# A change to a kernel

A Trainium2 kernel in raw Bass. Each change is traced through the code before it is run; then its result is given, and at the end why.

## The inputs

From the reference program:

~~~python
D_MODEL = 1024
BATCH = 1
SEQ = 512
DEPTH = 2
HEAD_DIM = 64
N_HEADS = 16
DIL_WINDOWS = (128, 512, 2048)
DIL_RATES = (1, 4, 16)
N_DIL = 3
N_KV_HEADS = 2
CMP_STRIDE = 16
CMP_LEN = 32
CMP_HIDDEN = 128
SEL_BLOCK = 64
N_SELECT = 16
SLIDE_WINDOW = 512
D_FF = 2816
Q_BLOCK = 128
ROPE_THETA = 10000.0
EPS = 1e-6
DEPTH_2 = 1
D_MIX = D_MODEL
D_LRU = D_MIX // 2
D_CONV = D_MIX - D_LRU
LRU_HEADS = 8
LRU_HEAD_DIM = D_LRU // LRU_HEADS
LRU_CONV_WIDTH = 4
LRU_C = 8.0
LRU_A_MIN = 0.9
LRU_A_MAX = 0.999
CONV_GROUPS = 8
CONV_GROUP_DIM = D_CONV // CONV_GROUPS
CONF_KERNEL = 31
PEER_HEADS = 8
PEER_N_KEYS = 128
PEER_N_EXPERTS = PEER_N_KEYS ** 2
PEER_D_QUERY = 256
PEER_HALF = PEER_D_QUERY // 2
PEER_TOPK = 16
PEER_BLOCK = 128
_drawn_inputs = setup_inputs
def setup_inputs(seed=0):
    out = dict(first_inputs(seed))
    for name, value in second_inputs(seed + 1).items():
        if name != "x":
            out[name + "_2"] = value
    return out
def setup_inputs(seed=0):
    import zlib
    import numpy as np
    out = dict(_drawn_inputs(seed))
    spreads = {}
    factors = {'a_q_gain': 6.881,
     'a_k_gain': 7.149,
     'kv_norm_g': 4.644,
     'kv_k_gain': 8.0,
     'b_q_gain': 8.0,
     'lru_b_rg_2': 36.591,
     'lru_b_ig_2': 7.661,
     'conf_norm_g_2': 13.964,
     'conf_norm_b_2': 15.289,
     'beta_lru_2': 17.473,
     'beta_conv_2': 18.682,
     'ffn_norm_g_2': 15.642,
     'final_norm_g_2': 8.694,
     'mix_norm_g_2': 2.744}
    for name, (base, spread) in spreads.items():
        noise = np.random.default_rng([zlib.crc32(name.encode()), seed]).standard_normal(out[name].shape)
        drawn = base * np.exp(spread * noise) if base else spread * noise
        out[name] = __import__('jax').numpy.asarray(drawn.astype(out[name].dtype))
    for name, factor in factors.items():
        out[name] = (out[name] * factor).astype(out[name].dtype)
    return out
~~~

## The kernel

This version passes the check below. Parts that the changes do not touch are left out, as marked.

~~~python
import concourse.bass as bass
import numpy as np
from concourse import mybir
from contextlib import ExitStack
F32 = mybir.dt.float32
F32R = mybir.dt.float32r
BF16 = mybir.dt.bfloat16
U32 = mybir.dt.uint32
ALU = mybir.AluOpType
ACT = mybir.ActivationFunctionType
AX = mybir.AxisListType
P = 128
T = 512
D = 1024
KT = D // P
# ... lines 16 to 22 left out
NB = T // P
# ... lines 24 to 39 left out
def scratch(k, ctx, name, shape, dt=F32):
    k.made += 1
    return ctx.enter_context(k.nc.sbuf_tensor(f"{name}_{k.made}", shape, dt))
def signals(k, ctx, prefix, names):
    made = {n: ctx.enter_context(k.nc.semaphore(prefix + n)) for n in names}
    ctx.callback(lambda: [k.nc.gpsimd.sem_clear(sem) for sem in made.values()])
    return made
# ... lines 47 to 63 left out
def split_hi(k, i, c):
    if isinstance(i, int) and i * 2 + c >= N_SLABS:
        return
    k.nc.scalar.wait_ge(k.raw_in[c % 2], 16 * (i + c // 2 + 1))
    k.nc.scalar.wait_ge(k.slab_used, 2 * i + c + 1)
    k.nc.scalar.activation(k.whi[:, c % 2, :], k.raw[:, c % 2, :], ACT.Copy).then_inc(k.hi_in, 1)
def split_lo(k, i, c):
# ... lines 71 to 74 left out
    nc.vector.tensor_tensor(k.wlo[:, c % 2, :], k.raw[:, c % 2, :], k.whi[:, c % 2, :].bitcast(F32),
                            ALU.subtract).then_inc(k.raw_free, 1)
def slab_ready(k, i, c):
    k.nc.tensor.wait_ge(k.raw_free, 2 * i + c + 3)
def mm3(k, out, slot, col, rhs_hi, rhs_lo, start, stop, m=P):
    mm = k.nc.tensor.matmul
    hi, lo = k.whi[:, slot, col:col + m], k.wlo[:, slot, col:col + m]
    mm(out, hi, rhs_hi, start=start, stop=False)
    mm(out, hi, rhs_lo, start=False, stop=False)
    return mm(out, lo, rhs_hi, start=False, stop=stop)
def mm3_moving(k, out, x_hi, x_lo, slot, col, n, start, stop):
    mm = k.nc.tensor.matmul
    hi, lo = k.whi[:, slot, col:col + n], k.wlo[:, slot, col:col + n]
    mm(out, x_hi, hi, start=start, stop=False)
    mm(out, x_hi, lo, start=False, stop=False)
    return mm(out, x_lo, hi, start=False, stop=stop)
def col(k, name, j=0, n=1):
    return k.cols[:, COL[name] + j:COL[name] + j + n]
ADA_RING = 4
class Ada:
    def __init__(self, k, ctx, base, ring=ADA_RING):
        self.ring, self.k, self.base = ring, k, base
        made = scratch(k, ctx, "ada_ring", [P, ring, D])
        self.slots = [made[:, j, :] for j in range(ring)]
        self.c = bank(k, 5, D)
        self.s = signals(k, ctx, "ada_", ("c", "used", "read", "cols"))
        self.slot_in = k.mini_in if base else k.init_in
        self.loaded = max(0, base - 2) * 2
# ... lines 103 to 107 left out
    def load(self, eng, d, i, m):
        eng.wait_ge(self.s["used"], 16 * i + m + 1)
# ... lines 110 to 113 left out
    def credit(self, ve):
        ve.sem_inc(self.s["used"], self.ring)
    def add(self, i, m):
        k, ve = self.k, self.k.nc.vector
        ve.wait_ge(self.slot_in[m % self.ring], 16 * (4 * i + self.loaded + m // self.ring + 1))
        slot = self.slots[m % self.ring]
        ve.scalar_tensor_tensor(slot, slot, 1.0, self.c, ALU.mult, ALU.mult,
                                accum_out=k.mod[:, bass.ds(16 * i + m + 8 * self.base, 1)]).then_inc(self.s["used"], 1)
    def columns(self, i, half):
        k, ve = self.k, self.k.nc.vector
        ve.wait_ge(self.s["used"], 16 * i + 8 * half + 8 + self.ring)
        at = bass.ds(16 * i + 8 * (half + self.base), KT)
        ve.tensor_tensor(k.mod[:, at], k.mod[:, at],
                         k.cols[:, bass.ds(16 * i + 8 * (half + self.base) + COL["b_ada"], KT)], ALU.add)\
            .then_inc(self.s["read"], 1)
    def gains(self, groups):
        k, ve = self.k, self.k.nc.vector
        ve.wait_ge(self.s["read"], groups)
        for g in range(self.base, self.base + groups):
            m = k.mod[:, 8 * g:8 * g + 8]
            if g in (9, 10):
                if g == 10:
                    ins = ve.scalar_tensor_tensor(k.gain[:, 48:56], m, 1.0, col(k, "kv_g", 0, 8), ALU.add, ALU.mult)
# ... lines 137 to 140 left out
            if kind == 1:
                ins = ve.scalar_tensor_tensor(k.gain[:, at:at + 8], m, 1.0, col(k, "norm_g", at, 8), ALU.add, ALU.mult)
# ... lines 143 to 145 left out
def stage_init(k, d):
    nc = k.nc
    with ExitStack() as ctx:
        par_in, const, ones = signals(k, ctx, "init_", ("par_in", "const", "ones")).values()
# ... lines 150 to 153 left out
        def _(sp):
# ... lines 155 to 158 left out
            sp.sem_inc(k.n["h"], KT)
# ... lines 160 to 176 left out
        def _(pe):
            pe.sem_inc(k.slab_used, 2)
            pe.wait_ge(ones, 1)
# ... lines 180 to 182 left out
        def _(ve):
            ve.sem_inc(k.raw_free, 2)
            ada.credit(ve)
            nc.vector.memset(k.eps[:], EPS)
            nc.vector.memset(k.ones[:], 1.0).then_inc(ones, 1)
# ... lines 188 to 201 left out
SUM_BANK = 7
def norm_square(k, act, n, t, ring, total=None):
    act.wait_ge(k.n["h"], KT * k.norms + n + 1)
    if total is None:
        if n > 1:
            act.wait_ge(k.n["summed"], KT * k.norms + n - 1)
    elif n > 2:
        act.wait_ge(k.n["summed"], KT * k.norms + n - 2)
    k.nc.scalar.activation(total if total is not None and n == 0 else ring[:, n % 2, :], k.h[:, t, :], ACT.Square)\
        .then_inc(k.n["sq"], 1)
def norm_add(k, ve, n, ring, total):
    ve.wait_ge(k.n["sq"], KT * k.norms + n + 1)
    if n > 1:
        ve.wait_ge(k.n["summed"], KT * k.norms + n - 1)
    k.nc.vector.tensor_tensor(total, total, ring[:, n % 2, :], ALU.add).then_inc(k.n["summed"], 1)
def unread_products(k, b, x, w, count):
    for _ in range(count):
        k.nc.tensor.matmul(bank(k, b), x, w, start=True, stop=True)
def norm_total(k, pe, total, rb=SUM_BANK):
    x, w = k.xh[:, 0, 0:P], k.xl[:, 0, :]
    pe.wait_ge(k.n["h"], KT * k.norms + 2)
    unread_products(k, 0, x, w, 7)
    pe.wait_ge(k.n["summed"], KT * k.norms + KT - 1)
    for b in range(NB):
        last = k.nc.tensor.matmul(bank(k, SUM_BANK, 1, b), total[:, b * P:(b + 1) * P], k.ones[:, 0:1],
                                  start=b == 0, stop=b == NB - 1)
    last.then_inc(k.n["summed"], 1)
    unread_products(k, 0, x, w, 3)
    norm_spread(k, pe, rb, k.norms + 1)
def norm_sum(k, pe, n, ring):
    pe.wait_ge(k.n["sq"], KT * k.norms + n + 1)
    for b in range(NB):
        last = k.nc.tensor.matmul(bank(k, SUM_BANK, 1, b), ring[:, n % 2, b * P:(b + 1) * P], k.ones[:, 0:1],
                                  start=n == 0 and b == 0, stop=n == KT - 1 and b == NB - 1)
    last.then_inc(k.n["summed"], 1)
def norm_warm(k, act):
    k.nc.scalar.activation(k.r4[:, 2, 0:1], k.ident[:, 0:1], ACT.Sqrt)
def norm_std(k, act):
    act.wait_ge(k.n["summed"], KT * k.norms + KT)
    k.nc.scalar.activation(k.r4[:, 0, :], bank(k, SUM_BANK, NB), ACT.Sqrt, scale=1.0 / D, bias=k.eps[:, 0:1])\
        .then_inc(k.n["std"], 1)
def norm_start(k, pe, f):
    pe.wait_ge(k.hi_in, f + 1)
    unread_products(k, 4, k.whi[:, f % 2, 0:P], k.whi[:, f % 2, 0:T], 5)
def norm_rinv(k, ve):
    V = k.nc.vector
    ve.wait_ge(k.n["std"], k.norms + 1)
    V.reciprocal(k.r4[:, 1, :], k.r4[:, 0, :]).then_inc(k.n["r4"], 1)
def norm_spread(k, pe, rb, norms):
    pe.wait_ge(k.n["r4"], norms)
    for b in range(NB):
# ... lines 253 to 286 stand in the diff
    mm = k.nc.tensor.matmul
    pe.wait_ge(k.n["hi"], KT * k.heads + t + 1)
    for out, c in zip(outs, cols):
        mm(out, k.whi[:, slot, c:c + P], k.xh[:, t, :], start=t == 0, stop=False)
        mm(out, k.wlo[:, slot, c:c + P], k.xh[:, t, :], start=False, stop=False)
    norm_tile(k, pe, t)
    for out, c in zip(outs, cols):
        last = mm(out, k.whi[:, slot, c:c + P], k.xl[:, t, :], start=False, stop=t == KT - 1)
    return last
def mm3_tile_moving(k, pe, t, outs, slot, c, n):
    mm = k.nc.tensor.matmul
    pe.wait_ge(k.n["hi"], KT * k.heads + t + 1)
    for r, out in enumerate(outs):
        x = k.xh[:, t, r * P:(r + 1) * P]
        mm(out, x, k.whi[:, slot, c:c + n], start=t == 0, stop=False)
        mm(out, x, k.wlo[:, slot, c:c + n], start=False, stop=False)
    norm_tile(k, pe, t)
# ... lines 304 to 310 stand in the diff
    MINIS = ((0, 1, 2), (3, 4, 5), (6, 7))
    LAST = (7, 0, 1, 2, 3, 4, 5, 6)
    with ExitStack() as ctx:
        hh = scratch(k, ctx, "hid_hi", [P, FT, T], F32R)
        hl = scratch(k, ctx, "hid_lo", [P, FT, T], F32R)
        sil = scratch(k, ctx, "silu", [P, 2, T], F32)
        ada = None
# ... lines 318 to 323 stand in the diff
        def up_steps(eng, body):
            with eng.Fori(0, 3) as i:
                for c in range(6):
                    body(3 * i, c, i)
            for c in range(18, n_in):
                body(0, c, None)
        @blk.sync
        def _(sp):
            two_step(sp, n_in + n_out, lambda i, c: load_slab(k, sp, i, c), f + 2)
# ... lines 333 to 340 left out
        def _(act):
            def up(i, c, it):
                act.wait_ge(k.slab_used, 2 * i + f + c + 3)
                act.wait_ge(hid_lo, 2 * i + c + 1)
                nc.scalar.activation(sil[:, c % 2, :], bank(k, c % 2), ACT.Silu).then_inc(silu_ready, 1)
                act.wait_ge(prod_ready, 2 * i + c + 3)
                nc.scalar.activation(hh[:, bass.ds(2 * i + c, 1), :], sil[:, c % 2:c % 2 + 1, :],
                                     ACT.Copy).then_inc(hid_hi, 1)
                split_hi(k, i, f + c + 2)
            norm_high(k, act, sil, norm[1], None if f > 0 else lambda: split_hi(k, 0, f + 1))
            if ada:
                ada.silu_c(act)
            up_steps(act, up)
            two_step(act, n_out - 1, lambda i, c: split_hi(k, i, c), f + n_in + 2)
# ... lines 355 to 363 stand in the diff
            ve.sem_inc(hid_lo, 2)
            if ada:
                ada.credit(ve)
            def up(i, c, it):
                making = ada is not None and it is not None
                if making:
                    for m in MINIS[c % 3]:
                        ada.add(it, KT * (c // 3) + m)
                ve.wait_ge(silu_ready, 2 * i + c + 1)
                nc.vector.tensor_tensor(sil[:, c % 2, :], sil[:, c % 2, :], bank(k, 2 + c % 2),
                                        ALU.mult).then_inc(prod_ready, 1)
                ve.wait_ge(hid_hi, 2 * i + c + 1)
                nc.vector.tensor_tensor(hl[:, bass.ds(2 * i + c, 1), :], sil[:, c % 2:c % 2 + 1, :],
                                        hh[:, bass.ds(2 * i + c, 1), :].bitcast(F32), ALU.subtract).then_inc(hid_lo, 1)
# ... lines 378 to 380 left out
            norm_low(k, ve, sil, norm[0], norm[1], SUM_BANK, between=None if f > 0 else lambda: split_lo(k, 0, f + 1))
# ... lines 382 to 386 left out
            two_step(ve, n_out - 1, lambda i, c: split_lo(k, i, c), f + n_in + 2)
            if ada:
                ve.wait_ge(ada.s["cols"], 1)
            for n, m in enumerate(LAST):
                if n < KT - 1:
                    ve.wait_ge(y_ready, n + 1)
                else:
                    ve.wait_ge(k.slab_used, f + n_in + n_out + 2)
                nc.vector.scalar_tensor_tensor(k.h[:, m, :], bank(k, m), gate[:, m:m + 1], k.h[:, m, :],
# ... lines 396 to 405 stand in the diff
                slab_ready(k, i, f + c)
                pe.wait_ge(prod_ready, 2 * i + c + 1)
                for kt in range(KT if first else 0):
                    last = mm3_tile(k, pe, kt, [bank(k, c % 2), bank(k, 2 + c % 2)], (f + c) % 2,
                                    [kt * 256, kt * 256 + P])
                for half in range(0 if first else 2):
                    for kt in range(KT):
                        last = mm3(k, bank(k, 2 * half + c % 2), (f + c) % 2, kt * 256 + half * P, k.xh[:, kt, :],
                                   k.xl[:, kt, :], kt == 0, kt == KT - 1)
                last.then_inc(k.slab_used, 1)
            if f == 0 or name == "ffn10":
                norm_spread(k, pe, SUM_BANK, k.norms)
            else:
                norm_start(k, pe, f)
# ... lines 420 to 424 left out
            for c in range(18, n_in):
                up(0, c, None)
            def down(i, c, first=False, last_one=False):
                slab_ready(k, i, f + n_in + c)
                for n, m in enumerate((4, 5, 6, 7, 0, 1, 2, 3) if first else LAST if last_one else range(KT)):
                    if first and m == 4:
                        pe.wait_ge(hid_lo, 4)
                    if first and m == 5 and ada:
                        pe.wait_ge(ada.s["read"], 6)
                    if first and m == 0:
                        pe.wait_ge(hid_lo, FT + 2)
                    for r in range(2):
                        t = bass.ds(4 * i + 2 * c + r, 1)
                        last = mm3(k, bank(k, m), (f + n_in + c) % 2, r * D + m * P,
                                   hh[:, t, :].rearrange("p a t -> p (a t)"), hl[:, t, :].rearrange("p a t -> p (a t)"),
# ... lines 440 to 446 stand in the diff
            down(0, 0, first=True)
            two_step(pe, n_out - 2, down, 1)
            down(0, n_out - 1, last_one=True)
    k.heads += 1
    k.norms += 1
def bank(k, b, n=T, at=0):
    return k.ps[:, b * T + at:b * T + at + n]
def heads(ap, n=8):
    return ap.rearrange("p (h d) -> p h d", h=n)
def over_heads(ap, n=8):
    return ap.unsqueeze(1).to_broadcast([P, n, ap.shape[1]])
# ... lines 458 to 461 left out
def stage_project_dilated(k, d, hf, norm, qkT, vt, vw, mask):
    nc = k.nc
    f = FIRST["qkv"] + 18 * hf
    with ExitStack() as ctx:
# ... lines 466 to 476 left out
        def wait_proj(eng, g, c, r):
            if r < NB - 1:
                eng.wait_ge(s["proj"], 9 * g + 3 * c + r + 1)
            else:
                eng.wait_ge(k.slab_used, 6 * g + f + 2 * c + 1 + 3)
# ... lines 482 to 501 left out
        def _(pe):
            pe.sem_inc(s["tr"], 4)
            def group(g, first=False):
                for c in range(3):
                    for part in range(2):
                        slab_ready(k, 3 * g, f + 2 * c + part)
                        early = first and c == 0 and part == 0
# ... lines 509 to 524 left out
                        last.then_inc(k.slab_used, 1)
# ... lines 526 to 543 left out
        def _(act):
            act.sem_inc(s["trc"], 4)
            def group(g, first=False):
                for c in range(3):
                    if not (first and c == 0):
                        split_hi(k, 3 * g, f + 2 * c + 1)
                    if c > 0:
                        for r in range(NB):
                            act.wait_ge(s["tr"], 8 * g + 4 * (c - 1) + r + 5)
                            dst = qkT[:, c - 1, bass.ds(g, 1), :, r * P:(r + 1) * P].rearrange("p a h m -> p (a h) m")
                            nc.scalar.activation(dst, heads(bank(k, 4 + r), 4), ACT.Copy).then_inc(s["trc"], 1)
# ... lines 555 to 570 left out
        def _(ve):
            V = nc.vector
            ve.sem_inc(s["freed"], 4)
            def group(g, first=False):
                for c in range(3):
# ... lines 576 to 584 left out
                    gain = gains[:, bass.ds(g + 3 * c, 1), :]
# ... lines 586 to 588 left out
                    V.tensor_tensor(tab[:, :, 1, 32:64], rope[:, :, 1, 32:64],
                                    gain[:, :, 0:32].to_broadcast([P, NB, 32]), ALU.mult).then_inc(s["tab"], 1)
                    split_lo(k, 3 * g, f + 2 * c + 2)
                    ve.wait_ge(s["tab"], 2 * g + c + 1)
                    for r in range(NB + 1):
                        n = 8 * g + 4 * c + r
                        if r < NB:
                            ve.wait_ge(s["sq"], n + 1)
                            V.tensor_reduce(ss[:], heads(sq[:]), AX.X, ALU.add).then_inc(s["chain"], 1)
# ... lines 598 to 629 left out
def stage_attend_dilated(k, d, hf, qkT, vt, vw, mask):
    nc = k.nc
    U = 4 * NB
    with ExitStack() as ctx:
# ... lines 634 to 658 left out
        def _(pe):
# ... lines 660 to 676 left out
            def turn(u, h2):
                v = 2 * u + h2
                pe.wait_ge(s["scaled"], v + 1)
# ... lines 680 to 723 left out
        def _(act):
# ... lines 725 to 739 left out
            def high(p):
                act.wait_ge(s["pv0"], 2 * p + 2)
                A(out_hi(p), bank(k, 6 + p % 2), ACT.Copy).then_inc(s["high"], 1)
# ... lines 743 to 753 left out
        def _(ve):
# ... lines 755 to 765 left out
            def scaled(u, h2):
                v = 2 * u + h2
                ve.wait_ge(s["exp"], v + 1)
                V.reciprocal(w[:, u % 3, h2:h2 + 1], den[:, u % 3, h2:h2 + 1]).then_inc(s["w"], 1)
                ve.wait_ge(s["w"], v + 1)
                V.tensor_scalar(sm[:, u % 3, h2, :], sm[:, u % 3, h2, :], w[:, u % 3, h2:h2 + 1], None, ALU.mult)\
                    .then_inc(s["scaled"], 1)
            def low(p):
                ve.wait_ge(s["high"], p + 1)
                V.tensor_tensor(out_lo(p), bank(k, 6 + p % 2), out_hi(p).bitcast(F32), ALU.subtract).then_inc(s["o"], 1)
# ... lines 776 to 790 left out
def stage_out_projection(k, name, gate, permuted=False, attention=True, saved=False, lru=None, rb=SUM_BANK):
    nc = k.nc
    f = FIRST[name]
    with ExitStack() as ctx:
        ring = scratch(k, ctx, "norm_ring", [P, 3, T])
        total = ring[:, 2, :]
# ... lines 797 to 809 left out
        def _(pe):
# ... lines 811 to 814 left out
            if lru is not None:
                slab_ready(k, 0, f)
                for kt in (4, 5, 6, 7, 0, 1, 2, 3):
                    if kt < 4:
                        pe.wait_ge(s["lo"], kt + 1)
                    for half in range(2):
                        last = mm3(k, out(half), f % 2, kt * 256 + half * P, k.xh[:, kt, :], k.xl[:, kt, :],
                                   kt == 4, kt == 3)
                        if kt == 3:
                            last.then_inc(k.slab_used if half else s["y"], 1)
            for c in range(0 if lru is None else 1, 4):
                slab_ready(k, 0, f + c)
                for half in range(2):
                    m = 2 * c + half
                    if attention and m == 0:
                        pe.wait_ge(s["lo"], KT)
# ... lines 831 to 833 left out
                    last.then_inc(k.slab_used if half else s["y"], 1)
# ... lines 835 to 853 left out
        def _(ve):
# ... lines 855 to 858 left out
            def low(kt):
                ve.wait_ge(s["hi"], kt + 1)
                nc.vector.tensor_tensor(k.xl[:, kt, :], lru[:, kt, :], k.xh[:, kt, :].bitcast(F32), ALU.subtract)\
                    .then_inc(s["lo"], 1)
# ... lines 863 to 906 left out
def stage_shared_kv(k, d, mod):
# ... lines 908 to 910 left out
    with ExitStack() as ctx:
# ... lines 912 to 1023 left out
        def _(ve):
# ... lines 1025 to 1040 left out
            def norm(c, rows, squares, source, dest, stat, gain):
# ... lines 1042 to 1080 left out
def stage_project_nsa(k, d, norm, qT, gates, rs, kk, kc, vz, vcb, qs, causal, mcmp):
    nc = k.nc
    f = FIRST["wq"]
    with ExitStack() as ctx:
# ... lines 1085 to 1125 left out
        def _(gp):
# ... lines 1127 to 1131 left out
            for h in range(1, 4):
                own, _ = own_rows(h)
# ... lines 1134 to 1136 left out
        def _(pe):
# ... lines 1138 to 1151 left out
            for c in range(2):
                for part in range(2):
                    slab_ready(k, 0, f + 2 * c + part)
                    early = c == 0 and part == 0
# ... lines 1156 to 1188 left out
        def _(act):
# ... lines 1190 to 1198 left out
            for c in range(2):
                if c == 1:
# ... lines 1201 to 1208 left out
                    own, _ = own_rows(0)
# ... lines 1210 to 1233 left out
        def _(ve):
# ... lines 1235 to 1242 left out
            for c in range(2):
# ... lines 1244 to 1246 left out
                if c == 0:
                    ve.wait_ge(s["keys_hi"], 1)
                    V.tensor_tensor(kc[0:HD, 1, :], kcp[:].rearrange("p v n -> p (v n)"), kc[0:HD, 0, :].bitcast(F32), ALU.subtract)
                    V.tensor_tensor(kk[0:HD, 1, :], kT.rearrange("p b v t -> p (b v t)"), kk[0:HD, 0, :].bitcast(F32),
                                    ALU.subtract).then_inc(s["keys_lo"], 1)
                    ve.wait_ge(s["tab"], 1)
                for r in range(NB):
# ... lines 1254 to 1256 left out
                    V.tensor_reduce(ss[:, r, 8 * c:8 * c + 8], heads(sq[:]), AX.X, ALU.add).then_inc(s["red"], 1)
# ... lines 1258 to 1261 left out
                    rope_mul(V, raw, heads(a[:]), heads(b[:]), tab[:, r, 0, :], tab[:, r, 1, :]).then_inc(s["mul"], 1)
                    ve.wait_ge(s["mul"], n + 1)
                    ve.sem_inc(s["freed"], 1)
# ... lines 1265 to 1271 left out
            own, other = own_rows(0)
# ... lines 1273 to 1275 left out
def stage_attend_nsa(k, d, qT, gates, rs, kk, kc, vz, vcb, qs, causal, mcmp):
    nc = k.nc
    NC, G, PAIRS = 32, 2 * NH, NH // 2
    with ExitStack() as ctx:
# ... lines 1280 to 1309 left out
        def queries(h):
            own, other = own_rows(h)
            return own, other, qT[own, :, h // 2, :]
        @blk.gpsimd
        def _(gp):
            for h in range(4, NH):
                own, _, src = queries(h)
                gp.wait_ge(s["s"], item(4 * ((h - 4) // 2) + 2 + h % 2, 3) + 1)
                gp.wait_ge(s["s"], item_c((h - 4) // 2) + 1)
                nc.gpsimd.tensor_copy(qs[own, h % 4, :, :], src).then_inc(s["qhi"], 1)
        @blk.tensor
        def _(pe):
# ... lines 1322 to 1349 left out
            def turn(g, c):
                if c == 0:
                    pe.wait_ge(s["scaled"], g + 1)
# ... lines 1353 to 1384 left out
            for g in range(-4, G + 1):
                ahead, now, turned = g + 4 < G, 0 <= g < G, 0 <= g + 1 < G
# ... lines 1387 to 1414 left out
        def _(act):
# ... lines 1416 to 1426 left out
            def scale_last(g):
                at, n = span(3)
                act.wait_ge(s["w"], g + 1)
                A(sm[:, g % 4, at:at + n], sm[:, g % 4, at:at + n], ACT.Copy, scale=w[:, g % 2, 3:4]).then_inc(s["scaled3"], 1)
            def copy(g, c):
# ... lines 1432 to 1435 left out
                A(pt_at(g, c, 0, WIDTH[c]), bank(k, 2 + n % 4, WIDTH[c]), ACT.Copy).then_inc(s["copied"], 1)
            def copy_c(p):
# ... lines 1438 to 1441 left out
                A(ptc[:, p % 2, :], k.ps[0:2 * NC, (2 + n % 4) * T:(3 + n % 4) * T], ACT.Copy).then_inc(s["copied"], 1)
            def out_high(p):
                act.wait_ge(s["pvc"], p + 1)
                act.wait_ge(s["pv2"], 2 * p + 2)
                A(k.xh[:, p, :], bank(k, 6 + p % 2), ACT.Copy).then_inc(s["xh"], 1)
# ... lines 1447 to 1465 left out
        def _(ve):
# ... lines 1467 to 1488 left out
            def scale(g, b):
# ... lines 1490 to 1493 left out
                if b == 2:
                    last.then_inc(s["scaled"], 1)
            def staged(h):
                own, other, src = queries(h)
# ... lines 1498 to 1501 left out
            def shifted_c(p):
# ... lines 1503 to 1508 left out
                V.tensor_tensor(c, bank(k, u % 2, 2 * NB * NC).rearrange("p (b h n) -> p b h n", b=NB, h=2),
                                mcmp[:].unsqueeze(2).to_broadcast([P, NB, 2, NC]), ALU.add).then_inc(s["maxed"], 1)
# ... lines 1511 to 1521 left out
            def scaled_c(p):
# ... lines 1523 to 1535 left out
                V.tensor_tensor(groups, groups, wc[:].rearrange("p b h -> p (b h)").unsqueeze(2)
                                .to_broadcast([P, 2 * NB, NC]), ALU.mult).then_inc(s["cscaled"], 1)
            def out_low(p):
                ve.wait_ge(s["xh"], p + 1)
                V.tensor_tensor(k.xl[:, p, :], bank(k, 6 + p % 2), k.xh[:, p, :].bitcast(F32), ALU.subtract).then_inc(s["o"], 1)
            for g in range(-4, G):
                scaling, ahead, compressed = 0 <= g + 2 < G, g + 4 < G, g % 4 == 3 and g + 1 < G
# ... lines 1543 to 1586 left out
TAPS, MARGIN = 31, 15
# ... lines 1588 to 1595 left out
    V = k.nc.vector
# ... lines 1597 to 1604 left out
def log_sigmoid(k, ve, ls, mx):
    V = k.nc.vector
    n = [0]
    def step(ins):
        n[0] += 1
        ins.then_inc(mx["lam"], 1)
        ve.wait_ge(mx["lam"], n[0])
# ... lines 1612 to 1617 left out
    step(V.tensor_scalar(acc, q2, 1.0 / 17, 1.0 / 15, ALU.mult, ALU.add))
    for c in (13, 11, 9, 7, 5, 3, 1):
        step(V.tensor_tensor(acc, acc, q2, ALU.mult))
        step(V.tensor_scalar(acc, acc, 1.0 / c, None, ALU.add))
    step(V.tensor_tensor(acc, acc, q, ALU.mult))
    step(V.tensor_scalar(m, col(k, "lam", 0, 8), 0.0, 8.0, ALU.min, ALU.mult))
    step(V.scalar_tensor_tensor(m, acc, -16.0, m, ALU.mult, ALU.add))
def lru_conv(k, ve, mx, z, xc):
    V = k.nc.vector
    for t in range(4):
        V.tensor_scalar(xc[:, t, :], z[:, 8 + t, :], col(k, "lconv_w", 8 + t), col(k, "lconv_b", t), ALU.mult, ALU.add)\
            .then_inc(mx["xc"], 1)
    for n, (tap, to, at, size) in enumerate(((0, 2, 0, T - 2), (1, 1, 0, T - 1), (3, 0, 1, T - 1))):
        for t in range(4):
            ve.wait_ge(mx["xc"], 4 * n + t + 1)
            V.scalar_tensor_tensor(xc[:, t, to:to + size], z[:, 8 + t, at:at + size], col(k, "lconv_w", 4 * tap + t),
                                   xc[:, t, to:to + size], ALU.mult, ALU.add).then_inc(mx["xc"], 1)
def stage_mixer_in(k, d, norm, z, glu, acc, diag, xc, ls, consts, mx):
    nc = k.nc
# ... lines 1637 to 1643 stand in the diff
            two_step(sp, 8, lambda i, c: load_slab(k, sp, i, c), f + 2)
            for dst, name in consts:
                sp.dma_start(dst[:], d[name]).then_inc(mx["const"], 16)
        @blk.tensor
        def _(pe):
            def step(i, c, first=False):
                slab_ready(k, i, f + c)
                pe.wait_ge(s["read"], 2 * i + c + 1)
                for kt in range(KT if first else 0):
                    last = mm3_tile(k, pe, kt, [bank(k, 2 * (c % 2)), bank(k, 2 * (c % 2) + 1)], (f + c) % 2,
                                    [kt * 256, kt * 256 + P])
                for half in range(0 if first else 2):
                    for kt in range(KT):
# ... lines 1657 to 1665 stand in the diff
            def step(i, c):
                if c > 0:
                    split_hi(k, i, f + c + 1)
                act.wait_ge(k.slab_used, 2 * i + f + c + 3)
# ... lines 1670 to 1681 stand in the diff
            for c in range(4, 8):
                step(0, c)
                for tap in range(8 * (c - 4), min(8 * (c - 3), TAPS)):
                    nc.scalar.activation(diag[:, tap, :], k.ident[:], ACT.Copy, scale=col(k, "cconv_w", 4 * tap + 3))
        @blk.vector
        def _(ve):
# ... lines 1688 to 1700 stand in the diff
            for n in range(EARLY[0]):
                conv_tap(k, ve, mx, glu, acc, n)
            split_lo(k, 0, f + 6)
            for n in range(EARLY[0], EARLY[1]):
                conv_tap(k, ve, mx, glu, acc, n)
            split_lo(k, 0, f + 7)
            ve.wait_ge(s["read"], 8)
            lru_conv(k, ve, mx, z, xc)
            split_lo(k, 0, f + 8)
            for n in range(EARLY[1], EARLY[2]):
                conv_tap(k, ve, mx, glu, acc, n)
    k.heads += 1
def stage_mixer(k, d, norm):
    nc = k.nc
    with ExitStack() as ctx:
        z = scratch(k, ctx, "mx_z", [P, 16, T])
        y = scratch(k, ctx, "mx_y", [P, 8, T])
        with ExitStack() as both:
# ... lines 1719 to 1724 left out
            glu = scratch(k, both, "cv_glu", [P, 4, T + 2 * MARGIN])
# ... lines 1726 to 1733 left out
def stage_branches(k, z, y, glu, acc, diag, xc, wgt, gones, rows, sel, ls, mx):
    nc = k.nc
    with ExitStack() as ctx:
# ... lines 1737 to 1751 left out
        def _(pe):
            mm = nc.tensor.matmul
            pe.wait_ge(mx["const"], 64)
            for n in range(16):
                dr, j, t = n // 8, n // 4 % 2, n % 4
                if n >= 6:
                    pe.wait_ge(s["gate"], n - 5)
                mm(bank(k, n % 6), wgt[:, dr, j, t, :], xc[:, t, :], start=True, stop=True).then_inc(s["mm"], 1)
# ... lines 1760 to 1767 left out
            pe.wait_ge(s["gate"], 16)
            for i, t in enumerate(CONV_ORDER):
# ... lines 1770 to 1775 left out
                mm(bank(k, i), gones[:], acc[:, t, :], start=True, stop=True).then_inc(s["mean"], 1)
# ... lines 1777 to 1786 left out
            for i in range(4):
                mm(bank(k, i), rows[:, i, :], turned, start=True, stop=True).then_inc(s["bc"], 1)
# ... lines 1789 to 1810 left out
        def _(act):
            A = nc.scalar.activation
            for n in range(16):
                dr, j, t = n // 8, n // 4 % 2, n % 4
                act.wait_ge(s["mm"], n + 1)
                A((fac if j == 0 else inp)[dr][:, t, :], bank(k, n % 6), ACT.Sigmoid,
                  bias=col(k, "b_rg" if j == 0 else "b_ig", 4 * dr + t)).then_inc(s["gate"], 1)
            act.wait_ge(s["gate"], 16)
# ... lines 1819 to 1840 left out
            A(acc[:, 3, :], bank(k, 7), ACT.Identity, bias=col(k, "cconv_b", 3)).then_inc(s["acc3"], 1)
            A(z[:, 12:16, :], z[:, 12:16, :], ACT.Gelu_apprx_tanh).then_inc(s["g"], 1)
            norm_warm(k, act)
            for i, t in enumerate(CONV_ORDER):
                act.wait_ge(s["cen"], i + 1)
                A(glu[:, i, 0:T], acc[:, t, :], ACT.Square).then_inc(s["csq"], 1)
# ... lines 1847 to 1851 left out
            A(turned, bank(k, 5)[0:8, :], ACT.Copy).then_inc(s["turn"], 1)
            act.wait_ge(s["var"], 4)
            for i, t in enumerate(CONV_ORDER):
# ... lines 1855 to 1858 left out
                A(glu[:, i, 0:T], y[:, 4 + t, :], ACT.Square).then_inc(s["ysq"], 1)
# ... lines 1860 to 1865 left out
            def high(t):
                act.wait_ge(s["scaled"], t + 1)
                A(k.xh[:, 4 + t, :], y[:, 4 + t, :], ACT.Copy).then_inc(s["hi"], 1)
# ... lines 1869 to 1875 left out
        def _(ve):
# ... lines 1877 to 1880 left out
            def gated(dr):
                ve.wait_ge(s["gate"], 8 * dr + 8)
# ... lines 1883 to 1905 left out
            def scaled(t):
                ve.wait_ge(s["spc"], 1)
                V.scalar_tensor_tensor(y[:, 4 + t, :], y[:, 4 + t, :], col(k, "beta_c", t), bank(k, CONV_SPREAD),
                                       ALU.mult, ALU.mult).then_inc(s["scaled"], 1)
            def low(t):
                ve.wait_ge(s["hi"], t + 1)
                V.tensor_tensor(k.xl[:, 4 + t, :], y[:, 4 + t, :], k.xh[:, 4 + t, :].bitcast(F32), ALU.subtract)
# ... lines 1913 to 1985 left out
def peer_order(pq, u):
    made = [pq[0]]
# ... lines 1988 to 1990 left out
def stage_peer(k, d, norm, out):
    nc = k.nc
    f = FIRST["peer"]
    NG = TD // 32
    PAIRS = 4 * 16 + 12 * 4
    with ExitStack() as ctx:
# ... lines 1997 to 2027 left out
        with ExitStack() as part:
            sb = into(part)
            ai = sb("px_ai", [P, 2, 2, TD])
            gt = sb("px_g", [P, 2, NG, 4, 32])
            pd = sb("px_pd", [P, 2, TD])
            gh, gl = sb("px_gh", [P, 2, 2, TD], F32R), sb("px_gl", [P, 2, 2, TD], F32R)
            sq, ot, gain = sb("px_sq", [P, D]), sb("px_o", [P, 2, D]), sb("px_gain", [P, D])
# ... lines 2035 to 2055 left out
        def value_steps(eng, body, between=None):
# ... lines 2057 to 2069 left out
        def free_act(sp, j):
            sp.wait_ge(s["act_out"], 16 * j + 16)
            sp.sem_inc(s["act_free"], 1)
# ... lines 2073 to 2075 left out
        def free_gates(sp, m):
            sp.wait_ge(s["g_out"], 16 * m + 16)
            sp.sem_inc(s["g_free"], 1)
        @blk.sync
        def _(sp):
# ... lines 2081 to 2083 left out
            sp.sem_inc(s["act_free"], 2)
            sp.sem_inc(s["g_free"], 2)
# ... lines 2086 to 2169 left out
        def keys_of(pe, h, j, i, n, between=None):
# ... lines 2171 to 2187 left out
        def values(pe, h, j, first=False, final=False):
# ... lines 2189 to 2191 left out
            for r in ((2, 0, 1) if first else range(NBD)):
# ... lines 2193 to 2195 left out
                for dh in range(2):
                    for half in range(2):
                        at = half * D + dh * T
                        hi, lo = gh[:, j % 2, half, tok], gl[:, j % 2, half, tok]
# ... lines 2200 to 2208 left out
        def _(pe):
            pe.sem_inc(s["ug"], 4)
            pe.sem_inc(s["mm"], 4)
# ... lines 2212 to 2234 left out
            def step(i, n):
                keys_of(pe, 4 * i, SPREAD_AT + n, 4 * i, f + 8 + SPREAD_AT + n, lambda half: gate_tokens(pe, i, 2 * n + half))
            def last_step(n):
                def between(half):
# ... lines 2239 to 2258 left out
        def _(act):
# ... lines 2260 to 2315 left out
            for j in PLAIN:
                split_hi(k, 0, f + 8 + j + 1)
                if j == PLAIN[1]:
                    act.wait_ge(s["ht3"], 1)
                    A(h_tok[:, NBD, :], bank(k, 6, D), ACT.Copy).then_inc(s["htc3"], 1)
                    exps(0, 7)
                gelus(0, j, 0, f + 8 + j)
            for j in range(3):
                act.wait_ge(s["tr"], j + 1)
                A(st[:, j, :], bank(k, 4 + j, TD), ACT.Copy).then_inc(s["st"], 1)
            A(minus_g[:], bank(k, 6, TD), ACT.Copy, scale=-1.0).then_inc(s["st"], 1)
            A(minus_i[:], bank(k, 4, TD), ACT.Copy, scale=-1.0).then_inc(s["st"], 1)
            act.wait_ge(s["st"], 5)
            act.sem_inc(s["act_a"], 1)
# ... lines 2330 to 2338 left out
            def step(i, n):
                at = 4 * i, SPREAD_AT + n, 4 * i, f + 8 + SPREAD_AT + n
                split_hi(k, 4 * i, f + 8 + SPREAD_AT + n + 1)
                for half in range(2):
                    gelu(*at, half)
                    gates_of(i, 2 * n + half)
# ... lines 2345 to 2354 left out
            for half in range(2):
                tail(0, TAIL_AT + half)
                for r in range(NBD):
# ... lines 2358 to 2360 left out
                    A(h_tok[:, r, T * half:T * half + T], bank(k, 4 + r), ACT.Copy).then_inc(s["htc"], 1)
# ... lines 2362 to 2380 left out
        def _(ve):
            V = nc.vector
            made = [0]
            def link(i, c, ins):
                made[0] += 1
                ins.then_inc(s["ch"], 1)
                ve.wait_ge(s["ch"], STEPS * (2 * i + c + 2) + made[0])
            tiles = [(r, h) for r in range(NB) for h in range(2)]
# ... lines 2389 to 2463 left out
            def one_hots(i, q, at_i):
                if at_i is not None:
                    ve.wait_ge(s["mm"], at_i)
# ... lines 2467 to 2472 left out
            def products(h, j):
                V.wait_ge(a_in[j % 2], 16 * h + 16 * (j // 2) + 16)
                for half in range(2):
                    if half == 0 and not (isinstance(h, int) and 2 * h + j < 1):
                        V.wait_ge(s["lo"], 4 * h + 2 * j)
                    gv = gt[:, (j // 2) % 2, :, 2 * (j % 2) + half, :]
                    V.tensor_tensor(pd[:, half, :].rearrange("p (g t) -> p g t", g=NG),
                                    ai[:, j % 2, half, :].rearrange("p (g t) -> p g t", g=NG), gv, ALU.mult)\
                        .then_inc(s["prod"], 1)
# ... lines 2482 to 2497 left out
            def lows(h, j):
                for half in range(2):
                    V.wait_ge(s["hi"], 4 * h + 2 * j + half + 1)
                    V.tensor_tensor(gl[:, j % 2, half, :], pd[:, half, :], gh[:, j % 2, half, :].bitcast(F32),
                                    ALU.subtract).then_inc(s["lo"], 1)
            ve.sem_inc(s["ch"], 2 * STEPS)
# ... lines 2504 to 2522 left out
            ve.sem_inc(s["chained"], 1)
# ... lines 2524 to 2531 left out
            def step(i, n):
                split_lo(k, 4 * i, f + 8 + SPREAD_AT + n + 1)
                for q in range(2):
                    one_hots(i, 2 * n + 4 + q, 16 * i + 2 * n + q + 5)
                for m in range(OPS_SPREAD):
                    dot(8 * OPS_SPREAD // WIDE, i, OPS_SPREAD * n + m)
# ... lines 2538 to 2601 left out
            ve.wait_ge(s["gain"], 16)
# ... lines 2603 to 2659 left out
def build(nc, d, out):
    k = Kit()
    k.nc = nc
    k.made = 0
    with ExitStack() as ctx:
        def sb(name, shape, dt=F32):
            return ctx.enter_context(nc.sbuf_tensor(name, shape, dt))
        k.cols = sb("cols", [P, N_COLS])
        k.mod = sb("mod", [P, COLS["b_ada"]])
        k.gain = sb("gain", [P, 56])
        k.gate = sb("gate", [P, 48])
        k.ident = sb("ident", [P, P])
        k.ones = sb("ones", [P, 8])
# ... lines 2673 to 2676 left out
        k.xh = sb("x_hi", [P, KT, T], F32R)
        k.xl = sb("x_lo", [P, KT, T], F32R)
# ... lines 2679 to 2689 left out
        k.slab_used = ctx.enter_context(nc.semaphore("slab_used"))
        k.norms = k.heads = 0
        k.n = {n: ctx.enter_context(nc.semaphore("norm_" + n)) for n in
               ("h", "sq", "summed", "std", "r4", "r", "scaled", "hi", "lo")}
# ... lines 2694 to 2700 left out
        def ga(l, s):
            return k.gain[:, 24 * l + 8 * s:24 * l + 8 * s + 8], k.mod[:, shift_of(l, s):shift_of(l, s) + 8]
        def gt(l, s):
            return k.gate[:, 24 * l + 8 * s:24 * l + 8 * s + 8]
        stages = [
            lambda: stage_init(k, d),
            lambda: stage_ffn(k, "ffn00", ga(0, 0), gt(0, 0), d, 2),
            lambda: stage_dilated(k, d, ga(0, 1), gt(0, 1)),
            lambda: stage_ffn(k, "ffn01", ga(0, 2), gt(0, 2), d, 8),
# ... lines 2710 to 2716 stand in the diff
        for stage in stages:
            stage()
def layouts(np, x, c, norm_g, w_ada, b_ada, ffn_w_in, ffn_w_out, a_w_qkv, a_q_gain, a_k_gain, a_w_o, kv_norm_g,
            w_ada_kv, b_ada_kv, w_kv, kv_k_gain, cmp_pos, phi_w1, phi_w2, b_w_qg, b_q_gain, b_w_o, mix_norm_g_2,
            w_in_2, lru_conv_w_2, lru_conv_b_2, lru_w_rg_2, lru_b_rg_2, lru_w_ig_2, lru_b_ig_2, lru_lambda_2,
            conf_conv_w_2, conf_conv_b_2, conf_norm_g_2, conf_norm_b_2, beta_lru_2, beta_conv_2, w_out_2,
            ffn_norm_g_2, peer_w_q_2, peer_sub_keys_2, peer_u_2, peer_v_2, final_norm_g_2):
    f = np.float32
    def tiles(v):
# ... lines 2726 to 2733 left out
    def put(name, a, at=0):
# ... lines 2735 to 2780 left out
~~~

## The check

Each version is built for the chip and then run in the instruction-level simulator with its race detector on. The run must end, and the outputs must be finite and agree with the reference within bounds. A version can fail by a data race, a semaphore race, a deadlock, NaN or inf, wrong values, a read of memory that it has not written, or a refusal by the build. The simulator fills memory that was never written with NaN and refuses most reads of bytes that still belong to an earlier tile.

## Change 1, to the kernel above

~~~diff
--- before.py
+++ after.py
@@ -253,34 +253,73 @@
         last = k.nc.tensor.matmul(bank(k, rb, P, b * P), k.r4[:, 1, b:b + 1].to_broadcast([P, P]), k.ident[:],
                                   start=True, stop=True)
     last.then_inc(k.n["r"], 1)
-def norm_high(k, act, stage, shift, between=None):
-    for t in range(KT):
-        act.wait_ge(k.n["scaled"], KT * k.heads + t + 1)
+IN_OLD = range(2)
+IN_NEW = range(2, KT)
+def norm_high(k, act, stage, shift, between=None, tiles=range(KT), ahead=0):
+    for t in tiles:
+        at = KT * (k.heads + ahead) + t + 1
+        act.wait_ge(k.n["scaled"], at)
         k.nc.scalar.activation(k.xh[:, t, :], stage[:, t % 2, :], ACT.Identity,
                                bias=0.0 if shift is None else shift[:, t:t + 1]).then_inc(k.n["hi"], 1)
         if t == 2 and between:
             between()
-def norm_low(k, ve, stage, gain, shift, rb, permuted=False, between=None):
+def norm_low(k, ve, stage, gain, shift, rb, permuted=False, between=None, tiles=range(KT), ahead=0):
     V = k.nc.vector
-    ve.wait_ge(k.n["r"], k.heads + 1)
+    done = KT * (k.heads + ahead)
+    ve.wait_ge(k.n["r"], k.heads + ahead + 1)
     def scaled(t):
         if t > 1:
-            ve.wait_ge(k.n["lo"], KT * k.heads + t - 1)
+            ve.wait_ge(k.n["lo"], done + t - 1)
         src, r, dst = k.h[:, t, :], bank(k, rb), stage[:, t % 2, :]
         if permuted:
             src = src.rearrange("p (m r) -> p r m", r=4)
             r = r.rearrange("p (m r) -> p r m", r=4)
             dst = dst.rearrange("p (r m) -> p r m", r=4)
         V.scalar_tensor_tensor(dst, src, gain[:, t:t + 1], r, ALU.mult, ALU.mult).then_inc(k.n["scaled"], 1)
-    scaled(0)
-    for t in range(KT):
-        if t + 1 < KT:
+    scaled(tiles[0])
+    for t in tiles:
+        if t + 1 in tiles:
             scaled(t + 1)
-        ve.wait_ge(k.n["hi"], KT * k.heads + t + 1)
+        ve.wait_ge(k.n["hi"], done + t + 1)
         V.scalar_tensor_tensor(k.xl[:, t, :], stage[:, t % 2, :], 0.0 if shift is None else shift[:, t:t + 1],
                                k.xh[:, t, :].bitcast(F32), ALU.add, ALU.subtract).then_inc(k.n["lo"], 1)
         if t == 4 and between:
             between()
+class Early:
+    def __init__(self, k, ctx, gain, order, f, banks, own):
+        self.k, self.gain, self.order, self.f, self.banks = k, gain, order, f, banks
+        made = scratch(k, ctx, "early_x", [P, 2, KT, T], F32R) if own else None
+        self.xh, self.xl = (made[:, 0], made[:, 1]) if own else (k.xh, k.xl)
+        self.s = signals(k, ctx, "early_", ("hi", "lo", "used"))
+    def high(self, act, n):
+        k, m = self.k, self.order[n]
+        act.wait_ge(k.n["h"], KT * k.norms + n + 1)
+        k.nc.scalar.activation(self.xh[:, m, :], k.h[:, m, :], ACT.Copy, scale=self.gain[:, m:m + 1])\
+            .then_inc(self.s["hi"], 1)
+    def low(self, ve, n):
+        k, m = self.k, self.order[n]
+        ve.wait_ge(self.s["hi"], n + 1)
+        k.nc.vector.scalar_tensor_tensor(self.xl[:, m, :], k.h[:, m, :], self.gain[:, m:m + 1],
+                                         self.xh[:, m, :].bitcast(F32), ALU.mult, ALU.subtract).then_inc(self.s["lo"], 1)
+    def products(self, pe, total, rb, sums_at, spread_at):
+        k, mm = self.k, self.k.nc.tensor.matmul
+        slab_ready(k, 0, self.f)
+        for n, m in enumerate(self.order):
+            if n == sums_at:
+                pe.wait_ge(k.n["summed"], KT * k.norms + KT - 1)
+                for b in range(NB):
+                    last = mm(bank(k, SUM_BANK, 1, b), total[:, b * P:(b + 1) * P], k.ones[:, 0:1],
+                              start=b == 0, stop=b == NB - 1)
+                last.then_inc(k.n["summed"], 1)
+            if n == spread_at:
+                norm_spread(k, pe, rb, k.norms + 1)
+            pe.wait_ge(self.s["lo"], n + 1)
+            for half, b in enumerate(self.banks):
+                last = mm3(k, bank(k, b), self.f % 2, m * 256 + half * P, self.xh[:, m, :], self.xl[:, m, :],
+                           n == 0, n == KT - 1)
+            last.then_inc(k.slab_used if n == KT - 1 else self.s["used"], 1)
+        if spread_at == KT:
+            norm_spread(k, pe, rb, k.norms + 1)
 def norm_tile(k, pe, t):
     pe.wait_ge(k.n["lo"], KT * k.heads + t + 1)
 def mm3_tile(k, pe, t, outs, slot, cols):
@@ -304,7 +343,7 @@
     for r, out in enumerate(outs):
         last = mm(out, k.xl[:, t, r * P:(r + 1) * P], k.whi[:, slot, c:c + n], start=False, stop=t == KT - 1)
     return last
-def stage_ffn(k, name, norm, gate, d=None, ada_base=None):
+def stage_ffn(k, name, norm, gate, d=None, ada_base=None, early_gain=None):
     nc = k.nc
     f = FIRST[name]
     n_in, n_out = FT, FT // 2
@@ -318,6 +357,7 @@
         if ada_base is not None:
             ada = Ada(k, ctx, ada_base)
         total = ada.slots[0][:, 0:T] if ada else scratch(k, ctx, "norm_total", [P, T])[:]
+        early = None if early_gain is None else Early(k, ctx, early_gain, LAST, f + n_in + n_out, (0, 1), False)
         silu_ready, prod_ready, hid_hi, hid_lo, y_ready = signals(
             k, ctx, "ffn_", ("silu", "prod", "hid_hi", "hid_lo", "y")).values()
         blk = ctx.enter_context(nc.Block(no_gpsimd_drain=True))
@@ -355,9 +395,16 @@
             norm_warm(k, act)
             for n, m in enumerate(LAST):
                 norm_square(k, act, n, m, sil, total)
-            if f > 0:
+                if early:
+                    early.high(act, n)
+                    if n == 4:
+                        split_hi(k, 0, f + n_in + n_out + 1)
+            if f > 0 and not early:
                 split_hi(k, 0, f + n_in + n_out + 1)
             norm_std(k, act)
+            if early:
+                act.wait_ge(early.s["used"], 3)
+                norm_high(k, act, sil, None, tiles=IN_OLD, ahead=1)
         @blk.vector
         def _(ve):
             ve.sem_inc(prod_ready, 2)
@@ -396,10 +443,16 @@
                                                ALU.mult, ALU.add).then_inc(k.n["h"], 1)
                 if n > 1:
                     norm_add(k, ve, n - 1, sil, total)
+                if early and n > 0:
+                    early.low(ve, n - 1)
             norm_add(k, ve, KT - 1, sil, total)
+            if early:
+                early.low(ve, KT - 1)
             norm_rinv(k, ve)
             if name in ("ffn01", "ffn11"):
                 split_lo(k, 0, f + n_in + n_out + 1)
+            if early:
+                norm_low(k, ve, sil, early_gain, None, SUM_BANK, tiles=IN_OLD, ahead=1)
         @blk.tensor
         def _(pe):
             def up(i, c, it, first=False):
@@ -440,7 +493,10 @@
                                    first and r == 0, last_one and r == 1)
                     if last_one:
                         last.then_inc(y_ready if n < KT - 1 else k.slab_used, 1)
-                if last_one:
+                if last_one and early:
+                    pe.wait_ge(k.n["h"], KT * k.norms + 3)
+                    early.products(pe, total, SUM_BANK, KT - 1, KT)
+                elif last_one:
                     norm_total(k, pe, total)
                 else:
                     last.then_inc(k.slab_used, 1)
@@ -1637,7 +1693,7 @@
     f = FIRST["win"]
     with ExitStack() as ctx:
         sig = scratch(k, ctx, "mi_sig", [P, 4, T])
-        s = signals(k, ctx, "mi_", ("read", "sig", "pad", "glu"))
+        s = signals(k, ctx, "mi_", ("z0", "rcopy", "read", "sig", "pad", "glu"))
         blk = ctx.enter_context(nc.Block(no_gpsimd_drain=True))
         @blk.sync
         def _(sp):
@@ -1657,9 +1713,8 @@
                         last = mm3(k, bank(k, 2 * (c % 2) + half), (f + c) % 2, kt * 256 + half * P, k.xh[:, kt, :],
                                    k.xl[:, kt, :], kt == 0, kt == KT - 1)
                 last.then_inc(k.slab_used, 1)
-            norm_start(k, pe, f)
-            step(0, 0, True)
-            step(0, 1)
+            step(0, 1, True)
+            pe.wait_ge(s["z0"], 1)
             two_step(pe, 6, step, 2)
         @blk.scalar
         def _(act):
@@ -1670,12 +1725,12 @@
                 nc.scalar.activation(z[:, bass.ds(4 * i + 2 * c, 2), :],
                                      bank(k, 2 * (c % 2), 2 * T).rearrange("p (a t) -> p a t", a=2), ACT.Copy)\
                     .then_inc(s["read"], 1)
-            act.sem_inc(s["read"], 2)
-            norm_high(k, act, sig, norm[1])
+            act.sem_inc(s["read"], 3)
+            norm_high(k, act, sig, norm[1], tiles=IN_NEW)
             nc.scalar.activation(ls[:, 0, :], col(k, "lam", 0, 8), ACT.Abs).then_inc(mx["ex"], 1)
             act.wait_ge(mx["ex"], 1)
             nc.scalar.activation(ls[:, 1, :], ls[:, 0, :], ACT.Exp, scale=-1.0).then_inc(mx["ex"], 1)
-            for c in range(4):
+            for c in range(1, 4):
                 step(0, c)
             act.wait_ge(s["read"], 6)
             nc.scalar.activation(sig[:], z[:, 4:8, :], ACT.Sigmoid).then_inc(s["sig"], 1)
@@ -1688,13 +1743,19 @@
             V = nc.vector
             V.memset(glu[:, :, 0:MARGIN], 0.0)
             V.memset(glu[:, :, MARGIN + T:], 0.0).then_inc(s["pad"], 1)
-            norm_low(k, ve, sig, norm[0], norm[1], SUM_BANK)
+            norm_low(k, ve, sig, norm[0], norm[1], SUM_BANK, tiles=IN_NEW)
+            V.tensor_copy(sig[:, 3, :], bank(k, SUM_BANK)).then_inc(s["rcopy"], 1)
+            ve.wait_ge(k.slab_used, f + 3)
+            ve.wait_ge(s["rcopy"], 1)
+            V.tensor_tensor(z[:, 0:2, :], bank(k, 0, 2 * T).rearrange("p (a t) -> p a t", a=2),
+                            sig[:, 3:4, :].to_broadcast([P, 2, T]), ALU.mult).then_inc(s["z0"], 1)
             split_lo(k, 0, f + 2)
             log_sigmoid(k, ve, ls, mx)
             for c in range(3, 5):
                 split_lo(k, 0, f + c)
             split_lo(k, 0, f + 5)
             ve.wait_ge(s["sig"], 1)
+            ve.wait_ge(s["z0"], 1)
             V.tensor_tensor(glu[:, :, MARGIN:MARGIN + T], z[:, 0:4, :], sig[:], ALU.mult).then_inc(s["glu"], 1)
             ve.wait_ge(s["pad"], 1)
             ve.wait_ge(s["glu"], 1)
@@ -2710,7 +2771,7 @@
             lambda: stage_shared_kv(k, d, (k.gain[:, 48:56], k.mod[:, 72:80])),
             lambda: stage_ffn(k, "ffn10", ga(1, 0), gt(1, 0), d, 14),
             lambda: stage_nsa(k, d, ga(1, 1), gt(1, 1)),
-            lambda: stage_ffn(k, "ffn11", ga(1, 2), gt(1, 2)),
+            lambda: stage_ffn(k, "ffn11", ga(1, 2), gt(1, 2), early_gain=col(k, "mix_g", 0, 8)),
             lambda: stage_mixer(k, d, (col(k, "mix_g", 0, 8), None)),
             lambda: stage_peer(k, d, (col(k, "ffn_g", 0, 8), None), out),
         ]
~~~

### Trace

1. The hunks, in the diff's order.
- `norm_high`/`norm_low` gain `tiles` and `ahead`, touching `k.n["scaled"|"hi"|"lo"|"r"]`, `k.xh`, `k.xl` and the stage buffer.
- `Early` is new: semaphores `hi`, `lo`, `used`; `k.xh`/`k.xl` when `own` is False; banks 0, 1 and 7.
- `stage_ffn`: ffn11 gets `Early` with order `LAST`, slab f+33 and banks (0, 1). On ACT it adds `early.high`, moves `split_hi` to n=4 and adds `norm_high` for tiles 0 and 1. On DVE it adds `early.low` and `norm_low` for tiles 0 and 1. On PE, `products` replaces `norm_total`.
- `stage_mixer_in`: semaphores `z0` and `rcopy`. PE drops `norm_start` and step 0. ACT credits `read` by 3, runs tiles 2..7 and starts at c=1. DVE forms `z[:, 0:2]` through `sig[:, 3]`.
- `build`: ffn11 receives `early_gain`.

2. Slab counts, with F = f+33 the first win slab (FT=22, n_out=11). Is F split before `products`? ACT and DVE run `two_step(..., n_out - 1, ...)` from f+24, ten slabs, so f+24..f+33 are covered. `slab_ready(k, 0, F)` waits `raw_free` ≥ F+3. The counter starts at 2 and gains one per slab, so slab F brings exactly F+3. The slot is F%2, as `mm3` uses. This closes.

3. Does the moved `split_hi(k, 0, F+1)` block ACT for ever at n=4? It waits `slab_used` ≥ F+2, which the last group of the final `down` gives with `last.then_inc(... else k.slab_used)`. That group waits for no ACT work of the tail, so ACT only stalls. DVE at n=5 needs `y_ready`; its `norm_add(4)` and `low(4)` need squares and highs already issued before the split. `norm_add(5)` waits for ACT, which resumes. No cycle.

4. Tail handshakes on ACT and DVE.
- n=0: the square goes to `total`, then high(0) writes tile 7. DVE does h0.
- n=1: h1, then `low(0)` waits `hi` ≥ 1.
- n=2: h2, `norm_add(1)` (`sq` +2), `low(1)`.
- n=4: the ACT square needs `summed` +2, from `norm_add(2)` in DVE iteration 3.
- n=7: h7, `norm_add(6)`, `low(6)`; then `norm_add(7)`, `low(7)`.

Each ACT square needs only earlier DVE iterations or the same iteration's h, and each `low` needs an ACT high placed before the next square. No cycle.

5. Does `early.high` overwrite `k.xh` while the up matmuls read it? It waits `k.n["h"]`; h waits `y_ready` or `slab_used` from PE matmuls issued after all up matmuls, and the Trainium skill's TensorE page says matmuls start and complete in program order. `early.low` follows the same chain for `k.xl`. Its read of `k.h`, written by DVE itself, is ordered through `hi`, whose ACT producer waited for h. Closed by `ve.wait_ge(self.s["hi"], n + 1)`.

6. Banks in `products`. Banks 0 and 1 hold y for m=0 and m=1, read at n=1 and n=2. `pe.wait_ge(k.n["h"], KT * k.norms + 3)` covers n=0..2, so 7, 0 and 1 are free. While n=3..7 are read from banks 2..6, PE writes 0 and 1 only. Trips:
- n=0 is tile 7, columns 7*256, start=True.
- n=1 is tile 0; n=2 is tile 1, giving `used`=3.
- n=7 is tile 6: first the sums into bank 7 after `summed` +7 (seven adds), whose increment makes +8; then `lo` ≥ 8, stop=True and `slab_used` becomes F+3.

The sums' `first_mm` clears bits in bank 7 only, so the groups open in 0 and 1 keep theirs.

7. Can the spread race with the standard deviation? `norm_std` waits `summed` +8 and reads bank 7; `norm_rinv` waits `std`; `norm_spread` waits `r4` ≥ norms+1, then rewrites bank 7. PE reaches the sums after `lo`=7, and DVE's `low(7)` comes before `norm_rinv`, so no cycle appears.

8. Rewriting tiles 0 and 1. Could ACT destroy `k.xh[:, 0]` or `[:, 1]` before the early products read them? `used` ≥ 3 means tiles 7, 0 and 1 are finished; later trips read 2..6. DVE's `k.xl` writes wait `hi` ≥ done+t+1, which follows ACT's wait. The stage `sil` slots were last read by `norm_add(6)` and `norm_add(7)`; `norm_low` waits `r`, which follows the sums and thus `summed` +7. Closed.

9. Shared counters. With `heads`=H in ffn11, `ahead=1` gives a base of 8(H+1); after `k.heads += 1` the mixer has the same base. `hi`, `lo` and `scaled` gain 2, then 6: 8 in all. The `r` wait is H+2 in both places. In the mixer `scaled(2)` waits `lo` ≥ base+1 and `scaled(4)` waits base+3, which is tile 2's low, protecting `sig[:, 0]`. `t + 1 in tiles` ends the loops at 1 and 7.

10. Mixer PE. `step(0, 1, True)` waits `raw_free` ≥ F+4; F+1 is split by ffn11's `split_hi` and `split_lo`. `read` ≥ 2 passes with 3. It writes banks 2 and 3, leaving 0, 1 and 7 alone. The removed `norm_start` waited `hi_in`; `split_lo` takes whi as an input, and `slab_ready` waits for it. Its products to bank 4 were unread. c=2 reuses banks 0 and 1 only after `pe.wait_ge(s["z0"], 1)`.

11. `read` arithmetic: the credit of 3 plus c=1,2,3 gives 6, as the sigmoid wants; plus c=4,5 gives 8, as `lru_conv` wants. PE c=3 needs 4, the copy of c=1 from banks 2 and 3. ACT c=1 splits F+2 on `slab_used` ≥ F+3, already reached, and waits F+4 from PE step 1. DVE gets to `split_lo(F+2)` after z0, whose wait F+3 is met; nothing there depends on step 2.

12. New DVE operands. `tensor_copy` takes bank 7 into SBUF; the product then has one PSUM tensor input, satisfying the Trainium skill's PSUM rule of at most one for VectorE. Reading two banks in one instruction is allowed by the advanced-details page. Shapes are [P,2,512] against `sig[:, 3:4, :]` broadcast to the same. `rcopy` orders the same-engine read after write, as the VectorE page requires.

13. Does ACT's sigmoid overwrite `sig[:, 3]` while z0 reads it? It waits `read` ≥ 6, hence the c=2 copy, hence PE c=2, which waited `z0`. Closed. The `glu` product reads `z[:, 0:4]` after both `sig` and `z0`; `z[:, 2:4]` is ACT's c=1 copy, covered by that same `read` ≥ 6.

14. Values. Early hi+lo equals h·mix_g, the product is linear, and `r` per token multiplies columns afterwards; the mixer has no shift (`None`). Gain columns follow m in both `high` and `low`. So z[0:2] matches up to rounding. No large buffer is added, since `own` is False.

15. Semaphore ends: `used` reaches 7, and PE's later sums, waited on through `summed`, `std` and `r`, prove those increments done before the clear after the Block. Each of `hi`, `lo` and `used` has a single incrementing engine.

16. No fault survives. The riskiest access is ACT's rewrite of `k.xh` tiles 0 and 1 during the early products, closed by `act.wait_ge(early.s["used"], 3)` with `LAST` starting 7, 0, 1. The bodies of `split_lo`, `load_slab` and `two_step` are left out and leave a small doubt. The forecast is a pass.

Verdict before the run: it passes the check (chance of passing: 90 in 100).

### Result

The version passed the check. It also gave the right result on a Trainium2 chip.

## Why change 1 passed

A near version failed with a data race:

~~~text
RaceCondition: Single-core race (core 0)
WRITE(silu_106) without proper synchronization with prior op READ(silu_106) which is Activation instruction #1114, but this WRITE is only synchronized with Activation instructions through #1113.
Prior Instruction I-16184 : ACT Activation wait:S[norm_scaled]>=49 out=[dt.float32r@x_hi_set:[[4096, 128], [1, 512]]] in=[dt.float32@silu_106_set:[[1024, 128], [1, 512]], 0, 1, 0] func=ActivationFunctionType.Identity  update:S[norm_hi]++1
[cut]
~~~

From that version to this one:

~~~diff
--- before.py
+++ after.py
@@ -256,17 +256,19 @@
 IN_OLD = range(2)
 IN_NEW = range(2, KT)
-def norm_high(k, act, stage, shift, between=None, tiles=range(KT)):
+def norm_high(k, act, stage, shift, between=None, tiles=range(KT), ahead=0):
     for t in tiles:
-        act.wait_ge(k.n["scaled"], KT * k.heads + t + 1)
+        at = KT * (k.heads + ahead) + t + 1
+        act.wait_ge(k.n["scaled"], at)
         k.nc.scalar.activation(k.xh[:, t, :], stage[:, t % 2, :], ACT.Identity,
                                bias=0.0 if shift is None else shift[:, t:t + 1]).then_inc(k.n["hi"], 1)
         if t == 2 and between:
             between()
-def norm_low(k, ve, stage, gain, shift, rb, permuted=False, between=None, tiles=range(KT)):
+def norm_low(k, ve, stage, gain, shift, rb, permuted=False, between=None, tiles=range(KT), ahead=0):
     V = k.nc.vector
-    ve.wait_ge(k.n["r"], k.heads + 1)
+    done = KT * (k.heads + ahead)
+    ve.wait_ge(k.n["r"], k.heads + ahead + 1)
     def scaled(t):
         if t > 1:
-            ve.wait_ge(k.n["lo"], KT * k.heads + t - 1)
+            ve.wait_ge(k.n["lo"], done + t - 1)
         src, r, dst = k.h[:, t, :], bank(k, rb), stage[:, t % 2, :]
         if permuted:
@@ -279,5 +281,5 @@
         if t + 1 in tiles:
             scaled(t + 1)
-        ve.wait_ge(k.n["hi"], KT * k.heads + t + 1)
+        ve.wait_ge(k.n["hi"], done + t + 1)
         V.scalar_tensor_tensor(k.xl[:, t, :], stage[:, t % 2, :], 0.0 if shift is None else shift[:, t:t + 1],
                                k.xh[:, t, :].bitcast(F32), ALU.add, ALU.subtract).then_inc(k.n["lo"], 1)
@@ -403,5 +405,5 @@
             if early:
                 act.wait_ge(early.s["used"], 3)
-                norm_high(k, act, sil, None, tiles=IN_OLD)
+                norm_high(k, act, sil, None, tiles=IN_OLD, ahead=1)
         @blk.vector
         def _(ve):
@@ -451,5 +453,5 @@
                 split_lo(k, 0, f + n_in + n_out + 1)
             if early:
-                norm_low(k, ve, sil, early_gain, None, SUM_BANK, tiles=IN_OLD)
+                norm_low(k, ve, sil, early_gain, None, SUM_BANK, tiles=IN_OLD, ahead=1)
         @blk.tensor
         def _(pe):
~~~

The easiest place to break is the tail of ffn11, where `norm_high` and `norm_low` run before `k.heads += 1`. Their thresholds must lie one whole set of eight above those ffn11's own normalisation already reached. `at = KT * (k.heads + ahead) + t + 1` with `ahead=1` does that, and `done` and `ve.wait_ge(k.n["r"], k.heads + ahead + 1)` do the same on DVE, where the `r` threshold rises by one.

The near version lacks `ahead`. Its message shows an ACT Identity from silu into x_hi, waiting `S[norm_scaled]>=49`: 8·6 + 0 + 1, so heads is 6 and t is 0. ffn11's first normalisation had already brought the counter to 56, so a tail wait of 49 holds nothing. ACT could read `sil[:, 0, :]` before DVE's tail `scaled(0)` writes it. The printed part of the message does not name the instruction of the WRITE; likely it is that one, with #1113 likely `norm_std`, which DVE had followed through `norm_rinv`. With `ahead=1` the wait is 57, met only by that write; `r` must reach 8, not 7.

The rule comes from the code: a wait on a running counter orders only if its threshold is not reached before the intended increment.

`act.wait_ge(early.s["used"], 3)` separately protects `k.xh` tiles 0 and 1; its removal is not run.

The trace in hindsight. Step 9 decided it: base 8(H+1) in the tail and the same base in the mixer after the increment, with `r` at H+2 in both. With H = 6 that is 56 and 8, so the tail's first `scaled` wait is 57. Step 8's stage-buffer closing rests on that `r` wait. Step 16 ranked the `k.xh` rewrite first, whereas the near version broke on the silu stage buffer; the trace had covered both. Steps 2 and 10 lean partly on `two_step`, whose body is left out, and on `split_lo`, of which only the lines before its subtraction are left out, its wait among them (step 16 calls its whole body left out, but its subtraction is printed); the pass settles that doubt for the simulator, and the right result on the chip is reported separately.

To carry over. When part of a stage's work moves ahead of the line that advances a Python-side count such as `k.heads`, recompute each semaphore threshold built from that count and check that earlier increments have not already met it.
